# A change to a kernel

A Trainium2 kernel in raw Bass. Each change is traced through the code before it is run; then its result is given, and at the end why.

## The inputs

From the reference program:

~~~python
D_MODEL = 1024
BATCH = 1
SEQ = 512
DEPTH = 2
N_MIXERS = 4
D_FF = 2816
NORM_EPS = 1e-6
N_SUBLAYERS = 3
N_ADA = 3 * N_SUBLAYERS
POOL_WINDOWS = (2, 4, 8, 16)
POOL_GROUP = D_MODEL // len(POOL_WINDOWS)
POOL_MAX_W = max(POOL_WINDOWS)
FOX_HEADS = 16
FOX_HEAD_DIM = D_MODEL // FOX_HEADS
FOX_BLOCK = 128
S5_GROUP = 16
S5_GROUPS = D_MODEL // S5_GROUP
S5_STATE = 64
S5_DT_MIN = 1e-3
S5_DT_MAX = 1e-1
CONV_WIDTH = 3
LAYERS_PER_MIXER = tuple(len(range(m, DEPTH, N_MIXERS)) for m in range(N_MIXERS))
N_BRANCH = 4
BRANCH_WIDTH = 256
MLA_HEADS = 4
MLA_Q_LORA = 384
MLA_KV_LORA = 128
MLA_NOPE = 64
MLA_ROPE = 32
MLA_V = 64
FNET_GROUPS = 4
FNET_GROUP_DIM = 64
DIFF_HEADS = 4
DIFF_HEAD_DIM = 32
HGRN_HEADS = 4
HGRN_KEY_DIM = 64
HGRN_VAL_DIM = 64
HGRN_CHUNK = 64
D_FF_2 = -(-8 * D_MODEL // (3 * 256)) * 256
ROPE_THETA = 10000.0
Q_BLOCK = 128
EPS = 1e-6
IN_TOTAL = sum(IN_WIDTHS)
_drawn_inputs = setup_inputs
def setup_inputs(seed=0):
    out = dict(first_inputs(seed))
    for name, value in second_inputs(seed + 1).items():
        if name != "x":
            out[name + "_2"] = value
    return out
def setup_inputs(seed=0):
    import zlib
    import numpy as np
    out = dict(_drawn_inputs(seed))
    spreads = {}
    factors = {'norm_g': 3.896,
     'pool_scale': 3.194,
     'fox_q_gain': 8.0,
     'fox_k_gain': 8.0,
     'ln_mix_2': 3.004,
     'mla_g_qa_2': 8.0,
     'mla_g_kva_2': 8.0,
     'mla_g_qn_2': 8.0,
     'mla_g_kn_2': 8.0,
     'diff_g_qn_2': 8.0,
     'diff_g_kn_2': 8.0,
     'diff_g_sub_2': 33.15,
     'hgrn_g_on_2': 30.564,
     'ln_ffn_2': 4.047,
     'diff_lk2_2': 3.165}
    for name, (base, spread) in spreads.items():
        noise = np.random.default_rng([zlib.crc32(name.encode()), seed]).standard_normal(out[name].shape)
        drawn = base * np.exp(spread * noise) if base else spread * noise
        out[name] = jnp.asarray(drawn.astype(out[name].dtype))
    for name, factor in factors.items():
        out[name] = (out[name] * factor).astype(out[name].dtype)
    return out
~~~

## The kernel

This version passes the check below. Parts that the changes do not touch are left out, as marked.

~~~python
from contextlib import ExitStack
import numpy as np
import concourse.bass as bass
from concourse import mybir
F32 = mybir.dt.float32
F32R = mybir.dt.float32r
BF16 = mybir.dt.bfloat16
U8 = mybir.dt.uint8
ALU = mybir.AluOpType
ACT = mybir.ActivationFunctionType
AX = mybir.AxisListType
P = 128
S = 512
# ... lines 14 to 23 left out
ADA_COLS = 512
# ... lines 25 to 38 left out
VEC, NVEC = vec_columns()
# ... lines 40 to 48 left out
        self.vec = 0
        self.z = 0
        self.square = 0
        self.item = 0
# ... lines 53 to 55 left out
        self.qk = 0
        self.turn = 0
        self.split_o = 0
        self.part = 0
        self.rot = 0
# ... lines 61 to 65 left out
def build(nc, A, out):
    ctx = ExitStack()
    with ctx:
        def sem(name):
            return ctx.enter_context(nc.semaphore(name))
# ... lines 71 to 106 left out
        sg = at("sg", [P, 2 * S], F32, "pairs")
# ... lines 108 to 117 left out
        vec = small("vec", NVEC)
        consts = small("consts", NCONST)
        ident, ones, blk64, blk32, rot32, rot96, mask = (
# ... lines 121 to 125 left out
        sgain = small("sgain", 8)
# ... lines 127 to 140 left out
        bank = [ctx.enter_context(nc.psum_tensor(f"bank{i}", [P, S], F32)) for i in range(8)]
# ... lines 142 to 175 left out
        dve_chain = sem("dve_chain")
# ... lines 177 to 181 left out
        z_ready = sem("z_ready")
# ... lines 183 to 189 left out
        gln_ready = sem("gln_ready")
        grstd_ready = sem("grstd_ready")
        gnormed = sem("gnormed")
# ... lines 193 to 196 left out
        turned = sem("turned")
# ... lines 198 to 207 left out
        v_turned = sem("v_turned")
        v_ready = sem("v_ready")
        cum_ready = sem("cum_ready")
        part_done = sem("part_done")
        mix_loaded = [sem(f"mix_loaded{i}") for i in range(2)]
        rope_loaded = sem("rope_loaded")
# ... lines 214 to 219 stand in the diff
        split_ready = sem("split_ready")
        hinit_ready = sem("hinit_ready")
        hkeys_ready = sem("hkeys_ready")
        hfac_ready = sem("hfac_ready")
        hscored = sem("hscored")
        hcopied = sem("hcopied")
# ... lines 226 to 238 left out
        def chunk(t, i, n=1):
            if isinstance(i, int):
                return t[:, i * S:(i + n) * S]
            return t[:, bass.ds(i * S, n * S)]
# ... lines 243 to 264 left out
        def rbuf(i, rows):
            return chunk((sg, prod)[i % 4 // 2], i % 2)[0:rows]
        def wk(i, m=1):
            return work[:, i * S:(i + m) * S]
        def rk(i):
            return work_r[:, i * S:(i + 1) * S]
# ... lines 271 to 306 left out
        def fox_high(kind, c):
            return rk((FOX_QH if kind == "q" else FOX_KH) + c % 2)
        def fox_low(kind, c):
            return rk(FOX_AT[kind] + c % 2)
        fox_cum_parts = rk(FOX_CUM + 1)
# ... lines 312 to 316 left out
        def branch_out(e, c):
            first = 4 * ((e + 1) % 2)
            return chunk(o_parts, first + c), chunk(o_parts, first + 2 + c)
# ... lines 320 to 328 left out
        MLA_UQ, MLA_UKV, MLA_Q, MLA_K, MLA_V, MLA_P = 14, 17, 5, 9, 18, 20
        DIFF_V, DIFF_ROPE, DIFF_O, DIFF_P = 6, 8, 10, 12
        H_Q, H_I, H_F, H_G, H_V, H_K, H_B, H_T, H_SUM, H_OUT = 0, 2, 4, 8, 10, 12, 16, 20, 26, 12
        def ex(i, m=1):
            return extra[:, i * S:(i + m) * S]
        rope_m = (ex(4), ex(5))
        rope_d = (wk(DIFF_ROPE), wk(DIFF_ROPE + 1))
# ... lines 336 to 340 left out
            return range(0, 3), range(3, min(6, n_blocks)), range(min(6, n_blocks), n_blocks)
        def token_rows(first, t):
            return wk(first + t // 2)[:, (t % 2) * 256:(t % 2) * 256 + 256]
        def mla_norms(l):
            qa, kva = VEC["mla_g_qa"] + 3 * l, VEC["mla_g_kva"] + l
            return [dict(srcs=[wk(0), wk(1), wk(2)], ones=ones, rows=P, scale=1.0 / 384,
# ... lines 347 to 360 stand in the diff
            return dict(heads=heads, p=lambda h, a: wk(MLA_P + 4 * (h % 2), 4), pt=lambda kc: ex(kc),
                        split=lambda c: branch_out(1, c), plain=None)
        def diff_norms(l):
            kn = vec[:, VEC["diff_kn"] + l:VEC["diff_kn"] + l + 1]
            return [dict(srcs=[wk(c)], ones=blk32, rows=P, scale=1.0 / 32,
                         outs=[(wk(c), wk(c), sgain[:, 2:3] if c < 2 else kn)]) for c in range(4)]
        diff_hi = (rk(4), rk(5), extra_r[:, 4 * S:5 * S], extra_r[:, 5 * S:6 * S])
        diff_ropes = dict(chunks=[wk(c) for c in range(4)], splits=[(wk(c), diff_hi[c], rk(c)) for c in range(4)],
                         rot=rot32, cos=rope_d[0], sin=rope_d[1], rows=P)
        def diff_attention():
            def rows(m):
                return slice((m % 4) * 32, (m % 4) * 32 + 32)
            def parts_of(c, m):
                return diff_hi[c][rows(m)], rk(c)[rows(m)]
            heads = [dict(maps=[(parts_of(m // 4, m), parts_of(2 + m // 4, m)) for m in (2 * h, 2 * h + 1)],
                          v=[token_rows(DIFF_V, t)[:, h * 64:(h + 1) * 64] for t in range(TB)]) for h in range(4)]
            return dict(heads=heads, p=lambda h, a: wk(DIFF_P + 8 * (h % 2) + 4 * a, 4),
                        pt=lambda kc: ex(kc), split=None, plain=lambda c: wk(DIFF_O + c), neglam=neglam[:, 0:1])
        diff_sub_norms = [dict(srcs=[wk(DIFF_O + c)], ones=blk64, rows=P, scale=1.0 / 64,
                               outs=[(wk(DIFF_O + c), wk(DIFF_O + c), sgain[:, 3:4])]) for c in range(2)]
        def hgrn_norms(l):
            g = vec[:, VEC["hgrn_on"] + l:VEC["hgrn_on"] + l + 1]
            return [dict(srcs=[wk(H_OUT + c)], ones=blk64, rows=P, scale=1.0 / 64,
                         outs=[(wk(H_OUT + c), wk(H_OUT + c), g)]) for c in range(2)]
# ... lines 385 to 445 left out
        def _(sp):
            n = Tally()
            def load(src, rel, i=0, per=STAGES, shape=None):
# ... lines 449 to 455 left out
                sp.dma_start(dst, src.rearrange("(k p) c -> p k c", p=P)).then_inc(w_loaded[slot], 16)
            def ada_load(m, v, back=0):
# ... lines 458 to 465 left out
                src = rows[:, col:col + ADA_COLS] if isinstance(v, int) else rows[:, bass.ds(col, ADA_COLS)]
                sp.dma_start(ada_slot(m), src).then_inc(ada_loaded[m % ADA_SLOTS], 16)
            def ffn(i):
# ... lines 469 to 495 left out
                def step_out(j):
                    for c in range(12):
                        k0, k = DOWN_K[c % 3]
                        col = j * (4 * P) + (c // 3) * P
                        src = w_out[k0 * P:(k0 + k) * P]
# ... lines 501 to 509 left out
            def branch_load(l, f):
# ... lines 511 to 514 left out
                src = A["w_branch_2"][l, BRANCHES[f // DC]][:, d * P:(d + 1) * P]
                sp.dma_start(branch_slot(wb_raw, g).rearrange("p (k c) -> p k c", k=2),
                             src.rearrange("(k p) c -> p k c", p=P)).then_inc(wb_loaded[g % 2], 16)
            def load_tables(l):
                sp.wait_ge(x_written, DC * n.norm)
                for src, dst in [(A["dft_seq"][0], wk(FNET_SEQ, 4)), (A["dft_seq"][1], wk(FNET_SEQ + 4, 4)),
# ... lines 521 to 523 left out
                    sp.dma_start(dst, src.rearrange("(k p) c -> p k c", p=P)).then_inc(mix_loaded[l], 16)
                for i in range(2):
                    sp.dma_start(rope_m[i][0:96], A["rope_m"][i]).then_inc(mix_loaded[l], 16)
# ... lines 527 to 565 left out
        def _(pool):
            n = Tally()
            def add_squares():
                if n.norm == N_NORMS:
                    return
                for d in range(DC - 1):
                    e = (DC - 1) * n.norm + d
                    pool.wait_ge(sq_ready, n.xchunk + d + 1)
                    if d == 0:
                        if n.norm:
                            pool.wait_ge(stat_ready, n.norm)
                        nc.gpsimd.tensor_copy(ssum[:], chunk(sq, d % 2)).then_inc(ss_added, 1)
                    else:
                        pool.wait_ge(ss_added, e)
                        nc.gpsimd.tensor_tensor(ssum[:], ssum[:], chunk(sq, d % 2), ALU.add).then_inc(ss_added, 1)
# ... lines 581 to 593 left out
        def _(act):
            n = Tally()
            def convert(rel, i=0, per=STAGES):
# ... lines 597 to 606 left out
                nc.scalar.activation(weights(u, per * i)[0], stage[:, slot * WORDS:(slot + 1) * WORDS],
                                     ACT.Copy).then_inc(w_hi_ready, 1)
            def squares(d, i=0, per=0):
# ... lines 610 to 625 left out
                nc.scalar.activation(chunk(sq, d % 2), chunk(x, d + per * i), ACT.Square).then_inc(sq_ready, 1)
# ... lines 627 to 633 left out
            def shifted(high, k, shift):
# ... lines 635 to 643 left out
                nc.scalar.activation(high, chunk(sg, k % 2), ACT.Identity, bias=bias).then_inc(h_hi_ready, 1)
# ... lines 645 to 675 left out
            def split_high(ready, count, src, hi):
                act.wait_ge(ready, count)
                nc.scalar.activation(hi, src, ACT.Copy).then_inc(qk_hi_ready, 1)
# ... lines 679 to 707 left out
            def roots(items):
                table("natural_log_exp_and_others")
                for g in range(0, len(items), 4):
                    group = items[g:g + 4]
                    for k, it in enumerate(group):
                        n.square += len(it["srcs"])
                        act.wait_ge(gsum_done, n.square)
                        if n.item + k >= 4:
                            act.wait_ge(gnormed, n.item + k - 3)
# ... lines 717 to 719 left out
                    for k, it in enumerate(group):
                        r = rbuf(n.item + k, it["rows"])
                        act.wait_ge(gln_ready, n.item + k + 1)
                        nc.scalar.activation(r, r, ACT.Exp, scale=-0.5).then_inc(grstd_ready, 1)
                    n.item += len(group)
            def split_roped(r, first, last):
                for src, hi, _ in r["splits"][first:last]:
                    n.rot += 1
                    split_high(roped, n.rot, src, hi)
            def attention(at_, fills, tail=False):
                heads = at_["heads"]
                mp = len(heads[0]["maps"])
                def exps(h, blocks):
                    for k in blocks:
# ... lines 734 to 736 left out
                        if h >= 2 and k == 0:
                            act.wait_ge(turned, n.turn + 4 * (h - 1))
# ... lines 739 to 742 left out
                def copies(h, kcs):
                    for kc in kcs:
                        t = n.turn + 4 * h + kc
                        act.wait_ge(turned, t + 1)
                        if h >= 1:
                            act.wait_ge(head_done, n.head + h)
                        nc.scalar.activation(at_["pt"](kc)[:], TURNS[t % 2][:], ACT.Copy).then_inc(pt_ready[t % 2], 1)
                def output_high(h):
                    act.wait_ge(head_done, n.head + h + 1)
                    if at_["split"]:
                        dst, src = at_["split"](h // 2)[0], bank[3][:]
                    else:
                        dst, src = at_["plain"](h // 2)[:, 0:S // 2], bank[3][:, 0:S // 2]
                    nc.scalar.activation(dst, src, ACT.Copy).then_inc(o_hi_ready, 1)
# ... lines 757 to 785 left out
            def pool_mixer():
                act.dma_start(wk(POOL_BAND, 3)[:, 0:4 * (2 * P + 16)], A["pool_band"]).then_inc(band_loaded, 16)
                base = (n.norm - 1) * DC
                def turned(k):
                    act.wait_ge(h_turned, k + 1)
                    nc.scalar.activation(wk(POOL_T + k), bank[k % 2][:], ACT.Copy).then_inc(h_turned_copied, 1)
                def high(k):
                    act.wait_ge(pooled, k + 1)
                    nc.scalar.activation(chunk(h_hi, k), bank[2 + k % 2][:], ACT.Copy).then_inc(pooled_hi_ready, 1)
# ... lines 795 to 813 left out
            def fox():
                def evict(kind, c):
# ... lines 816 to 824 left out
                    nc.scalar.activation(dst[0:rows], fox_bank(kind, c)[0:rows, :], ACT.Copy).then_inc(z_ready, 1)
                    if rel:
                        convert(rel + 2)
                def inverse_root(kind, c):
                    item = 2 * c + (kind == "k")
                    act.wait_ge(gsum_done, item + 1)
                    if item >= 4:
                        act.wait_ge(gnormed, item - 3)
# ... lines 833 to 835 left out
                    act.wait_ge(gln_ready, item + 1)
                    nc.scalar.activation(r, r, ACT.Exp, scale=-0.5).then_inc(grstd_ready, 1)
                def high(kind, c):
                    act.wait_ge(gnormed, 2 * c + (kind == "k") + 1)
                    if c >= 2:
                        act.wait_ge(score_ready, 8 * (c - 1))
                    nc.scalar.activation(fox_high(kind, c), fox_raw(kind, c), ACT.Copy).then_inc(qk_hi_ready, 1)
                def turned_v(c):
                    act.wait_ge(v_turned, c + 1)
                    nc.scalar.activation(fox_raw("v", c), fox_bank("v", c)[:], ACT.Copy).then_inc(v_ready, 1)
# ... lines 846 to 855 left out
                def copies(c):
                    if c:
                        act.wait_ge(head_done, 2 * c)
                    for r in range(2):
                        act.wait_ge(fox_turned, 5 * c + r + 1)
                        nc.scalar.activation(fox_pt(0, r), fox_turns(0, r), ACT.Copy).then_inc(fox_pt_act, 1)
                    act.wait_ge(fox_turned, 5 * c + 5)
                    nc.scalar.activation(ex(2), bank[2][:], ACT.Copy).then_inc(fox_pt_act, 1)
                def split_out(c):
                    act.wait_ge(head_done, 2 * c + 2)
                    nc.scalar.activation(chunk(o_hi, c), bank[7][:], ACT.Copy).then_inc(o_hi_ready, 1)
# ... lines 867 to 912 left out
            def parts(dsts):
                for dst in dsts:
                    rows, cols = dst.shape
                    act.wait_ge(part_done, n.part + 1)
                    nc.scalar.activation(dst, bank[(n.z - n.zbase) % 4][0:rows, 0:cols], ACT.Copy) \
                        .then_inc(z_ready, 1)
                    n.part += 1
                    n.z += 1
            def splits(srcs, e):
                for c, src in enumerate(srcs):
                    nc.scalar.activation(branch_out(e, c)[0], src, ACT.Copy).then_inc(split_hi, 1)
                n.split += len(srcs)
            def recurrence(p):
                base = n.level // len(LEVELS)
                f = H_PASS[p]
                def keys(e):
# ... lines 929 to 934 left out
                    for half in range(2):
                        nc.scalar.activation(hv(h_turns(e), LEVELS[e])[:, :, half],
                                             hv(wk(H_K + 2 * half + p), LEVELS[e])[:, :, half], ACT.Copy)                             .then_inc(hkeys_ready, 1)
# ... lines 938 to 942 left out
                for e in range(MASKED, len(LEVELS)):
# ... lines 944 to 946 left out
                    for hp in range(2):
# ... lines 948 to 950 left out
                        if h < P:
                            own = h_own(p, hp)
                            got = bank[2 * (e % 3) + hp][:].rearrange("p (b c) -> p b c", b=TB)
                            for i in range(P // h):
                                rows, cols = slice(i * h, (i + 1) * h), slice((i ^ 1) * h, ((i ^ 1) + 1) * h)
                                nc.scalar.activation(own[rows, :, cols], got[rows, :, cols], ACT.Copy) \
                                    .then_inc(hcopied, 1)
                        else:
                            for c in range(TB):
                                run = c * P // h ^ 1
                                nc.scalar.activation(h_chunk(p, hp, c)[:, run * h:(run + 1) * h], h_bank(e, hp, c),
                                                     ACT.Copy).then_inc(hcopied, 1)
# ... lines 963 to 965 left out
                nc.scalar.activation(wk(H_OUT + p), bank[4][:], ACT.Copy).then_inc(hout_copied, 1)
            def mix(l):
# ... lines 968 to 975 left out
                parts([wk(FNET_A + t) for t in range(TB)])
                project("mla", 0, wk(0))
                parts([wk(FNET_O + c) for c in range(2)])
                act.wait_ge(z_ready, n.z)
                splits([wk(FNET_O + c) for c in range(2)], 0)
                for c in range(1, 4):
                    project("mla", c, wk(c))
                project("mla", 4, wk(4), 32)
# ... lines 984 to 998 stand in the diff
                    act.dma_start(rope_d[i], A["rope_d"][i]).then_inc(rope_loaded, 16)
                n.zbase = n.z
                for c in range(5):
                    project("diff", c, wk(c))
                roots(diff_norms(l)[0:2])
                project("diff", 5, wk(5))
                branch_high(DIFF_FILL)
                parts([token_rows(DIFF_V, t) for t in range(TB)])
                roots(diff_norms(l)[2:4])
                fill(DIFF_FILL)
                split_roped(diff_ropes, 0, 4)
# ... lines 1010 to 1015 left out
                act.wait_ge(gnormed, n.item)
                splits([wk(DIFF_O + c) for c in range(2)], 2)
# ... lines 1018 to 1023 left out
                parts([token_rows(H_V, t) for t in range(TB)])
# ... lines 1025 to 1030 left out
                splits([wk(H_OUT + c) for c in range(2)], 3)
                def merged_high(d):
                    act.wait_ge(merged_ready, (MERGES - DC) * (l + 1) - DC + d + 1)
                    nc.scalar.activation(chunk(m_hi, d), wk(MERGED + d), ACT.Copy, scale=0.5).then_inc(m_hi_ready, 1)
# ... lines 1035 to 1043 left out
            act.dma_start(vec[:], A["vec_table"]).then_inc(consts_loaded, 16)
            act.dma_start(consts[:], A["consts"]).then_inc(consts_loaded, 16)
            act.wait_ge(consts_loaded, 48)
            nc.scalar.activation(cond[:], vec[:, VEC["c"]:VEC["c"] + DC], ACT.Silu).then_inc(silu_c, 1)
            act.wait_ge(lb_steps, 1)
            nc.scalar.activation(lbw[:, 4:12], lbw[:, 4:12], ACT.Exp).then_inc(lb_steps, 1)
            for d in range(DC):
                act.wait_ge(x_in_t, d + 1)
                if d == DC - 1:
                    (first, rest), (t_first, t_rest) = halves(x, d), halves(bank[d % 4], 0)
                    nc.scalar.activation(first, t_first, ACT.Copy).then_inc(x_half, 1)
                    nc.scalar.activation(rest, t_rest, ACT.Copy).then_inc(x_written, 1)
                else:
                    nc.scalar.activation(chunk(x, d), bank[d % 4][:], ACT.Copy).then_inc(x_written, 1)
# ... lines 1058 to 1080 left out
        def _(dve):
            n = Tally()
            chain = [0]
            def link(ins):
                chain[0] += 1
                ins.then_inc(dve_chain, 1)
                dve.wait_ge(dve_chain, chain[0])
            def convert(rel, i=0, per=STAGES):
# ... lines 1089 to 1092 left out
                hi, lo = weights(u, per * i)
# ... lines 1094 to 1096 left out
            def ada_add(m, v=0):
# ... lines 1098 to 1102 left out
                if k == 0:
                    if not (isinstance(v, int) and n.vec == ADA_FIRST and v == 0):
                        dve.wait_ge(mod_summed, n.vec - ADA_FIRST + 1 + v)
# ... lines 1106 to 1110 left out
            def ada_finish(v=0):
                dve.wait_ge(mod_summed, n.vec - ADA_FIRST + v + 2)
# ... lines 1113 to 1116 left out
                nc.vector.tensor_tensor(dst, MODS[:, 0:DC], b, ALU.add).then_inc(mod_ready, 1)
            def norm(s):
# ... lines 1119 to 1129 left out
                def low(k):
# ... lines 1131 to 1137 left out
                    if k == 0:
                        for half, (lo, t, hi) in enumerate(zip(halves(h_lo, 0), halves(sg, 0), halves(h_hi, 0))):
                            dve.wait_ge((h_hi_half, h_hi_ready)[half], (n.norm, e)[half] + 1)
                            ins = nc.vector.scalar_tensor_tensor(lo, t, shift[:, 0:1], hi.bitcast(F32), ALU.add,
# ... lines 1142 to 1176 left out
            def residual(d, y, i=0, per=0):
# ... lines 1178 to 1183 left out
                nc.vector.scalar_tensor_tensor(chunk(x, d + per * i), y, cd, chunk(x, d + per * i),
                                               ALU.mult, ALU.add).then_inc(x_written, 1)
# ... lines 1186 to 1245 left out
            def split_low(src, hi, lo):
                dve.wait_ge(qk_hi_ready, n.qk + 1)
                nc.vector.tensor_tensor(lo, src, hi.bitcast(F32), ALU.subtract).then_inc(qk_ready, 1)
                n.qk += 1
# ... lines 1250 to 1256 left out
            def fill(f):
# ... lines 1258 to 1263 left out
                if f >= DC:
# ... lines 1265 to 1269 left out
                    nc.vector.tensor_tensor(m, m, gs[:], ALU.add).then_inc(merged_ready, 1)
# ... lines 1271 to 1276 left out
            def normalise(items):
                for it in items:
                    r = rbuf(n.item, it["rows"])
                    dve.wait_ge(grstd_ready, n.item + 1)
                    for dst, src, gn in it["outs"]:
                        ins = nc.vector.scalar_tensor_tensor(dst[0:it["rows"]], src[0:it["rows"]],
                                                             gn[0:it["rows"]], r, ALU.mult, ALU.mult)
                    ins.then_inc(gnormed, 1)
                    n.item += 1
            def attention(at_, fills, tail=False):
# ... lines 1287 to 1312 left out
                def output_low(h):
                    dve.wait_ge(o_hi_ready, n.opair + h // 2 + 1)
                    if at_["split"]:
                        hi, lo_ = at_["split"](h // 2)
                        ins = nc.vector.tensor_tensor(lo_, bank[3][:], hi.bitcast(F32), ALU.subtract)
# ... lines 1318 to 1335 left out
            def pool_mixer(s):
# ... lines 1337 to 1342 left out
                link(nc.vector.tensor_tensor(coef[:], coef[:], vec[:, VEC["pool_scale"]:VEC["pool_scale"] + DC],
# ... lines 1344 to 1354 left out
                n.unit += 4
            def splits(srcs, e):
                for c, src in enumerate(srcs):
                    dve.wait_ge(split_hi, n.split + c + 1)
                    hi, lo = branch_out(e, c)
                    nc.vector.tensor_tensor(lo, src, hi.bitcast(F32), ALU.subtract).then_inc(split_ready, 1)
                n.split += len(srcs)
            def ropes(r, first, last):
                for i in range(first, last):
                    xc, t = r["chunks"][i], chunk(sg, i % 2)[0:r["rows"]]
                    dve.wait_ge(rot_done, n.rot + 1)
                    link(nc.vector.tensor_tensor(t, bank[n.rot % 4][0:r["rows"], :], r["sin"], ALU.mult))
                    link(nc.vector.tensor_tensor(xc, xc, r["cos"], ALU.mult))
                    nc.vector.tensor_tensor(xc, xc, t, ALU.add).then_inc(roped, 1)
                    n.rot += 1
                    if i > first:
                        split_low(*r["splits"][i - 1])
                split_low(*r["splits"][last - 1])
            def layer_products(l):
                a = VEC["lam"] + 4 * l
                link(nc.vector.tensor_tensor(neglam[:, 0:1], vec[:, a:a + 1], vec[:, a + 1:a + 2], ALU.mult))
                nc.vector.tensor_tensor(neglam[:, 1:2], vec[:, a + 2:a + 3], vec[:, a + 3:a + 4], ALU.mult) \
                    .then_inc(lam_steps, 1)
            def layer_scalars(l):
                init = 0.8 - 0.6 * float(np.exp(-0.3 * l))
                for col, name, f in ((1, "mla_qn", 96.0 ** -0.5), (2, "diff_qn", 32.0 ** -0.5),
# ... lines 1381 to 1386 stand in the diff
                if l == 0:
                    link(nc.vector.memset(lb[:, 0:4], 0.0))
                    link(nc.vector.memset(lb[:, 4:8], 1.0))
                else:
                    link(nc.vector.tensor_tensor(lb[:, 0:4], lbw[:, 12:16], lbw[:, 4:8], ALU.mult))
                    link(nc.vector.tensor_scalar(lb[:, 4:8], lb[:, 0:4], -1.0, 1.0, ALU.mult, ALU.add))
            def gates(l):
                for c in range(4):
                    f = wk(H_F + c)
                    link(nc.vector.tensor_scalar(f, f, lb[:, 4 + c:5 + c], lb[:, c:c + 1], ALU.mult, ALU.add))
                link(nc.vector.tensor_scalar(wk(H_K, 4), wk(H_F, 4), -1.0, 1.0, ALU.mult, ALU.add))
            def totals(first, last):
                for h in LEVELS[first:last]:
                    runs = h_all_totals(h // 2).rearrange("p (n t) -> p n t", t=2)
                    link(nc.vector.tensor_tensor(h_all_totals(h), runs[:, :, 0], runs[:, :, 1], ALU.mult))
# ... lines 1402 to 1406 left out
            def recurrence(p):
                base = n.level // len(LEVELS)
                f = H_PASS[p]
                def longer(e):
# ... lines 1411 to 1415 left out
                    for chunk_, half, back in ((H_K, 0, 0), (H_K + 2, 1, 1), (H_B, 0, 1), (H_B + 2, 1, 0)):
                        if chunk_ == H_B:
                            dve.wait_ge(hscored, 2 * (n.level + e))
                        part = hv(wk(chunk_ + p), g)[:, :, half]
                        total = h_totals(2 * back + p, g).rearrange("p (n t) -> p n t", t=2)
                        other = total[:, :, 1 - half:2 - half].to_broadcast([P, S // (2 * g), g])
                        nc.vector.tensor_tensor(part, part, other, ALU.mult).then_inc(hfac_ready, 1)
# ... lines 1423 to 1442 left out
            def mix(l, s):
# ... lines 1444 to 1449 left out
                splits([wk(FNET_O + c) for c in range(2)], 0)
# ... lines 1451 to 1453 left out
                dve.wait_ge(z_ready, n.z + 2)
# ... lines 1455 to 1457 left out
                dve.wait_ge(z_ready, n.z + 3)
                square(latents, 2)
                square(compressed, 0)
                next_weights("mla", 4)
                n.z += 4
                dve.wait_ge(z_ready, n.z)
# ... lines 1464 to 1487 stand in the diff
                for c in range(4):
                    next_weights("diff", c)
                norms = diff_norms(l)
                dve.wait_ge(z_ready, n.z + 4)
                squares(norms[0:2])
                next_weights("diff", 4)
# ... lines 1494 to 1497 left out
                normalise(norms)
                dve.wait_ge(gnormed, n.item)
                dve.wait_ge(rope_loaded, 32 * (l + 1))
                ropes(diff_ropes, 0, 4)
# ... lines 1502 to 1507 left out
                normalise(diff_sub_norms)
                next_weights("hgrn", H_ORDER[0])
                splits([wk(DIFF_O + c) for c in range(2)], 2)
# ... lines 1511 to 1513 left out
                dve.wait_ge(z_ready, n.z)
                gates(l)
                next_weights("hgrn", H_ORDER[4])
                nc.vector.tensor_tensor(wk(H_SUM, 2), wk(H_K, 2), wk(H_K + 2, 2), ALU.add).then_inc(hinit_ready, 1)
# ... lines 1518 to 1523 left out
                dve.wait_ge(z_ready, n.z + 4)
# ... lines 1525 to 1535 left out
                dve.wait_ge(gnormed, n.item)
                dve.wait_ge(z_ready, n.z)
# ... lines 1538 to 1553 left out
            def fox(s):
                def low_weights(kind, c):
                    convert(fox_unit[kind, c] + 2)
                def squared(kind, c):
                    q = 2 * c + (kind == "k")
                    dve.wait_ge(z_ready, fox_unit[kind, c] + 1)
                    if q >= 2:
                        dve.wait_ge(gsum_done, q - 1)
                    src = fox_raw(kind, c)
                    nc.vector.tensor_tensor(chunk(sq, q % 2), src, src, ALU.mult).then_inc(gsq_ready, 1)
                def normed(kind, c):
                    item = 2 * c + (kind == "k")
                    dve.wait_ge(grstd_ready, item + 1)
                    gn = sgain[:, 0:1] if kind == "q" else vec[:, VEC["fox_k"]:VEC["fox_k"] + 1]
                    nc.vector.scalar_tensor_tensor(fox_raw(kind, c), fox_raw(kind, c), gn, rbuf(item, P), ALU.mult,
                                                   ALU.mult).then_inc(gnormed, 1)
                def low(src, hi, lo):
                    dve.wait_ge(qk_hi_ready, n.qk + 1)
                    nc.vector.tensor_tensor(lo, src, hi.bitcast(F32), ALU.subtract).then_inc(qk_ready, 1)
# ... lines 1573 to 1582 left out
                def normalise(c):
                    dve.wait_ge(exp_ready, 8 * c + 8)
                    link(nc.vector.reciprocal(rinv[:, 0:8], rsum[:, 0:8]))
                    for (b, r), _, _ in FOX_READS:
                        p = wk(FOX_P + 4 * r, 4)[:, b * S:b * S + (b + 1) * P]
                        col = r * 4 + b
                        nc.vector.tensor_scalar(p, p, rinv[:, col:col + 1], None, ALU.mult).then_inc(p_scaled, 1)
# ... lines 1590 to 1602 left out
                dve.wait_ge(z_ready, 1)
# ... lines 1604 to 1613 left out
                nc.vector.tensor_tensor_scan(cum, prod[0:16, S:2 * S], f, 0.0, ALU.mult, ALU.add).then_inc(cum_ready, 1)
# ... lines 1615 to 1678 left out
            for k in range(DC):
# ... lines 1680 to 1682 left out
                else:
                    dve.wait_ge(ada_first_added, k)
                    ins = nc.vector.scalar_tensor_tensor(ada_first_acc[:], ada_first[:, k], cond[:, k:k + 1],
# ... lines 1686 to 1711 left out
        def _(pe):
# ... lines 1713 to 1738 left out
            def ada_sum(v=0):
                pe.wait_ge(ada_added, (n.vec - ADA_FIRST + v + 1) * ADA_PER_VEC)
                pe.wait_ge(mod_ready, n.vec + v)
# ... lines 1742 to 1798 left out
            def free_bank():
                at_ = n.z - n.zbase
                if n.z:
                    pe.wait_ge(z_ready, n.z - 3 if at_ >= 4 else n.zbase)
# ... lines 1803 to 1813 left out
            def branch(l, f):
# ... lines 1815 to 1824 left out
                for c in range(2):
                    hi, lo = branch_out(f // DC, c)
# ... lines 1827 to 1838 left out
            def stat(it, a):
                rows, q = it["rows"], n.square
                pe.wait_ge(gsq_ready, q + 1)
                if a == 0 and n.item >= 2:
                    pe.wait_ge(gln_ready, n.item - 1)
# ... lines 1844 to 1848 left out
            def attention(at_, l, fills, tail=False):
# ... lines 1850 to 1866 left out
                def turn(h, kc):
# ... lines 1868 to 1873 left out
                    ins.then_inc(turned, 1)
# ... lines 1875 to 1970 left out
            def part(emit):
                emit(free_bank()).then_inc(part_done, 1)
                n.part += 1
            def ropes(r, first, last):
                for xc in r["chunks"][first:last]:
                    if n.rot >= 4:
                        pe.wait_ge(roped, n.rot - 3)
                    nc.tensor.matmul(bank[n.rot % 4][0:r["rows"], :], r["rot"], xc, start=True, stop=True) \
                        .then_inc(rot_done, 1)
                    n.rot += 1
                    n.qk += 1
# ... lines 1982 to 2028 left out
            def mix(l):
# ... lines 2030 to 2033 left out
                pe.wait_ge(z_ready, n.z)
                pe.wait_ge(mix_loaded[l], 16 * 6)
                for t in range(TB):
# ... lines 2037 to 2041 left out
                    part(emit)
                turned_in = n.z
                project("mla", 0)
                pe.wait_ge(z_ready, turned_in)
                for c in range(2):
                    def emit(b):
                        for m in range(2 * TB):
                            sin, t = m // TB, m % TB
                            ins = nc.tensor.matmul(b[:], wk(FNET_A + t)[:, c * 256 + sin * P:c * 256 + sin * P + P],
                                                   wk(FNET_SEQ + 4 * sin + t), start=m == 0, stop=m == 2 * TB - 1)
                        return ins
                    part(emit)
                for c in range(1, 4):
                    project("mla", c)
                latents, compressed = mla_norms(l)
                stat(latents, 0)
                stat(latents, 1)
                project("mla", 4, 32)
# ... lines 2060 to 2065 stand in the diff
                        for k in range(3):
                            ins = nc.tensor.matmul(b[0:96, :], w_uq[:, k, h * 96:(h + 1) * 96], wk(k), start=k == 0,
                                                   stop=k == 2)
                        return ins
                    part(emit)
                for h in range(4):
                    part(lambda b: nc.tensor.matmul(b[0:64, :], w_ukv[:, h * P:h * P + 64], wk(3), start=True,
# ... lines 2073 to 2078 left out
                for t in range(TB):
                    part(lambda b: nc.tensor.matmul(b[:, 0:256], wk(3)[:, t * P:(t + 1) * P], w_v, start=True,
                                                    stop=True))
                stats(heads[4:6])
                gate(MLA_FILL + 1, 2, 4)
                stats(heads[6:8])
                gate(MLA_FILL + 1, 4, DC)
                pe.wait_ge(z_ready, n.z)
                pe.wait_ge(gnormed, n.item - 4)
# ... lines 2088 to 2095 stand in the diff
                pe.wait_ge(qk_ready, n.qk)
                attention(mla_attention(), l, MLA_FILL + 4)
                n.zbase = n.z
                for c in range(5):
                    project("diff", c)
                norms = diff_norms(l)
                stats(norms[0:2])
                project("diff", 5)
                pe.wait_ge(z_ready, n.z)
# ... lines 2105 to 2107 left out
                pe.wait_ge(z_ready, n.z)
                pe.wait_ge(gnormed, n.item)
                ropes(diff_ropes, 0, 4)
# ... lines 2111 to 2113 left out
                pe.wait_ge(roped, n.rot)
                pe.wait_ge(qk_ready, n.qk)
# ... lines 2116 to 2122 left out
                pe.wait_ge(z_ready, n.z)
# ... lines 2124 to 2126 left out
                pe.wait_ge(z_ready, n.z)
# ... lines 2128 to 2138 left out
            def fox():
                def unit(kind, c, k0=0, k1=DC):
                    if k0 == 0:
                        if kind == "k":
                            pe.wait_ge(v_ready, c) if c else pe.wait_ge(z_ready, 1)
# ... lines 2144 to 2149 left out
                def stat(kind, c):
                    item = 2 * c + (kind == "k")
                    pe.wait_ge(gsq_ready, item + 1)
                    nc.tensor.matmul(fox_bank(kind, c)[:], blk64, chunk(sq, item % 2), start=True, stop=True) \
                        .then_inc(gsum_done, 1)
                def turn_v(c):
                    pe.wait_ge(z_ready, fox_unit["v", c] + 1)
# ... lines 2157 to 2318 left out
BRANCHES = (1, 0, 2, 3)
# ... lines 2320 to 2333 left out
        OWN_UNITS.add(sum(UNITS_OF[s_[0]] for s_ in STAGE_ORDER[:at_]) + 1)
# ... lines 2335 to 2358 left out
def constants():
# ... lines 2360 to 2368 left out
    rot = -1.0 * ((i[:, None] == i[None] + 16) & first[None]) + ((i[:, None] == i[None] - 16) & ~first[None])
    put("rot32", rot)
    rot96 = rot.copy()
# ... lines 2372 to 2387 left out
    cos, sin = np.tile(np.cos(ang), (2, 1)), np.tile(np.sin(ang), (2, 1))
    rope_m = np.stack([np.concatenate([np.ones((64, S)), cos]), np.concatenate([np.zeros((64, S)), sin])])
    rope_d = np.stack([np.tile(cos, (4, 1)), np.tile(sin, (4, 1))])
# ... lines 2391 to 2396 left out
def kernel(**inputs):
# ... lines 2398 to 2404 left out
    A = {name: nc.dram_tensor(f"in_{name}", a.shape, mybir.dt.from_np(a.dtype), kind="ExternalInput").ap()
# ... lines 2406 to 2410 left out
~~~

## The check

Each version is built for the chip and then run in the instruction-level simulator with its race detector on. The run must end, and the outputs must be finite and agree with the reference within bounds. A version can fail by a data race, a semaphore race, a deadlock, NaN or inf, wrong values, a read of memory that it has not written, or a refusal by the build. The simulator fills memory that was never written with NaN and refuses most reads of bytes that still belong to an earlier tile.

## Change 1, to the kernel above

~~~diff
--- before.py
+++ after.py
@@ -214,6 +214,9 @@
         lam_steps = sem("lam_steps")
         lb_steps = sem("lb_steps")
         kr_placed = sem("kr_placed")
+        kr_gained = sem("kr_gained")
+        kr_roped = sem("kr_roped")
+        kr_copied = sem("kr_copied")
         rot_done = sem("rot_done")
         roped = sem("roped")
         split_hi = sem("split_hi")
@@ -347,14 +350,14 @@
                          outs=[(wk(c), wk(c), vec[:, qa + c:qa + c + 1]) for c in range(3)]),
                     dict(srcs=[wk(3)], ones=ones, rows=P, scale=1.0 / P, outs=[(wk(3), wk(3), vec[:, kva:kva + 1])])]
         def mla_head_norms(l):
-            kn = vec[:, VEC["mla_kn"] + l:VEC["mla_kn"] + l + 1]
             return [dict(srcs=[wk(c)], ones=ones, rows=96, scale=1.0 / 96,
-                         outs=[(wk(c), wk(c), sgain[:, 1:2] if c < MLA_K else kn)])
+                         outs=[(wk(c), wk(c), sgain[:, 1:2] if c < MLA_K else sgain[:, 4:5])])
                     for c in list(range(MLA_Q, MLA_Q + 4)) + list(range(MLA_K, MLA_K + 4))]
-        mla_ropes = dict(chunks=[wk(c)[0:96] for c in list(range(MLA_Q, MLA_Q + 4)) + list(range(MLA_K, MLA_K + 4))],
-                         splits=[(wk(c)[0:96], rk(c - MLA_Q if c < MLA_K else 13 + c - MLA_K)[0:96], rk(c)[0:96])
-                                 for c in list(range(MLA_Q, MLA_Q + 4)) + list(range(MLA_K, MLA_K + 4))],
+        kr, kr_turned = wk(4)[64:96], wk(MLA_P)
+        mla_ropes = dict(chunks=[wk(MLA_Q + h)[0:96] for h in range(4)],
+                         splits=[(wk(MLA_Q + h)[0:96], rk(h)[0:96], rk(MLA_Q + h)[0:96]) for h in range(4)],
                          rot=rot96[0:96, 0:96], cos=rope_m[0][0:96], sin=rope_m[1][0:96], rows=96)
+        mla_keys = [(wk(MLA_K + h)[0:96], rk(13 + h)[0:96], rk(MLA_K + h)[0:96]) for h in range(4)]
         def mla_attention():
             heads = [dict(maps=[((rk(h)[0:96], rk(MLA_Q + h)[0:96]), (rk(13 + h)[0:96], rk(MLA_K + h)[0:96]))],
                           v=[token_rows(MLA_V, t)[:, h * 64:(h + 1) * 64] for t in range(TB)]) for h in range(4)]
@@ -984,15 +987,21 @@
                 branch_high(MLA_FILL)
                 roots(mla_norms(l))
                 fill(MLA_FILL)
+                parts([kr_turned[0:96]])
                 parts([wk(MLA_Q + h)[0:96] for h in range(4)])
                 parts([wk(MLA_K + h)[0:64] for h in range(4)])
                 roots(mla_head_norms(l)[0:4])
                 parts([token_rows(MLA_V, t) for t in range(TB)])
                 roots(mla_head_norms(l)[4:8])
+                act.wait_ge(kr_roped, l + 1)
+                for h in range(4):
+                    ins = nc.scalar.activation(wk(MLA_K + h)[64:96], kr, ACT.Copy)
+                ins.then_inc(kr_copied, 1)
                 fill(MLA_FILL + 1)
                 split_roped(mla_ropes, 0, 4)
+                for h, (src, hi, _) in enumerate(mla_keys):
+                    split_high(gnormed, n.item - 3 + h, src, hi)
                 fill(MLA_FILL + 2)
-                split_roped(mla_ropes, 4, 8)
                 fill(MLA_FILL + 3)
                 attention(mla_attention(), MLA_FILL + 4)
                 for i in range(2):
@@ -1381,6 +1390,9 @@
                                      (3, "diff_sub", 1.0 - init)):
                     link(nc.vector.tensor_scalar(sgain[:, col:col + 1], vec[:, VEC[name] + l:VEC[name] + l + 1], f,
                                                  None, ALU.mult))
+                kn = VEC["mla_kn"] + l
+                nc.vector.tensor_scalar(sgain[0:64, 4:5], vec[0:64, kn:kn + 1], 1.0, None, ALU.mult)
+                link(nc.vector.memset(sgain[64:96, 4:5], 1.0))
                 dve.wait_ge(lam_steps, 3 * l + 3)
                 link(nc.vector.tensor_tensor(neglam[:, 0:1], neglam[:, 3:4], neglam[:, 2:3], ALU.subtract))
                 link(nc.vector.tensor_scalar(neglam[:, 0:1], neglam[:, 0:1], -init, None, ALU.add))
@@ -1464,24 +1476,36 @@
                 for h in range(4):
                     ins = nc.vector.tensor_copy(wk(MLA_K + h)[64:96], wk(4)[0:32])
                 ins.then_inc(kr_placed, 1)
+                dve.wait_ge(kr_placed, l + 1)
+                kn = VEC["mla_kn"] + l
+                nc.vector.tensor_scalar(kr, wk(MLA_K)[64:96], vec[64:96, kn:kn + 1], None, ALU.mult) \
+                    .then_inc(kr_gained, 1)
                 branch_low(MLA_FILL)
                 normalise([latents, compressed])
                 fill(MLA_FILL)
+                dve.wait_ge(z_ready, n.z + 1)
+                dve.wait_ge(mix_loaded[l], 16 * 6)
+                t = kr_turned[64:96]
+                link(nc.vector.tensor_tensor(t, t, mla_ropes["sin"][64:96], ALU.mult))
+                link(nc.vector.tensor_tensor(kr, kr, mla_ropes["cos"][64:96], ALU.mult))
+                nc.vector.tensor_tensor(kr, kr, t, ALU.add).then_inc(kr_roped, 1)
+                n.z += 1
                 heads = mla_head_norms(l)
                 dve.wait_ge(z_ready, n.z + 4)
                 squares(heads[0:4])
                 dve.wait_ge(z_ready, n.z + 8)
-                dve.wait_ge(kr_placed, l + 1)
                 squares(heads[4:6])
                 normalise(heads[0:4])
                 squares(heads[6:8])
-                normalise(heads[4:8])
                 n.z += 12
                 dve.wait_ge(gnormed, n.item)
-                dve.wait_ge(mix_loaded[l], 16 * 6)
-                ropes(mla_ropes, 0, 4)
+                ropes(mla_ropes, 0, 2)
+                dve.wait_ge(kr_copied, l + 1)
+                normalise(heads[4:8])
                 fill(MLA_FILL + 1)
-                ropes(mla_ropes, 4, 8)
+                ropes(mla_ropes, 2, 4)
+                for key in mla_keys:
+                    split_low(*key)
                 fill(MLA_FILL + 2)
                 fill(MLA_FILL + 3)
                 attention(mla_attention(), MLA_FILL + 4)
@@ -2060,6 +2084,8 @@
                 stat(latents, 2)
                 stat(compressed, 0)
                 fill(l, MLA_FILL)
+                pe.wait_ge(kr_gained, l + 1)
+                part(lambda b: nc.tensor.matmul(b[0:96, :], rot96[64:96, 0:96], kr, start=True, stop=True))
                 pe.wait_ge(gnormed, n.item)
                 for h in range(4):
                     def emit(b):
@@ -2088,8 +2114,7 @@
                 ropes(mla_ropes, 0, 4)
                 branch(l, MLA_FILL + 1)
                 gate(MLA_FILL + 2)
-                pe.wait_ge(gnormed, n.item)
-                ropes(mla_ropes, 4, 8)
+                n.qk += 4
                 branch(l, MLA_FILL + 2)
                 fill(l, MLA_FILL + 3)
                 pe.wait_ge(roped, n.rot)
~~~

### Trace

1. The diff, hunk by hunk.
 - Three semaphores are added: `kr_gained`, `kr_roped`, `kr_copied`.
 - `mla_head_norms` uses `sgain[:, 4:5]` for the keys. `kr` is `wk(4)[64:96]` and `kr_turned` is `wk(20)`. `mla_ropes` shrinks from eight chunks to the four queries. `mla_keys` lists hi/lo targets `rk(13..16)` and `rk(9..12)`.
 - ACT evicts one more part into `kr_turned[0:96]`. After `roots(heads[4:8])` it copies `kr` into rows 64:96 of `wk(9..12)`, and it splits the keys after `gnormed`.
 - DVE builds `sgain` column 4.
 - DVE multiplies the gain into `kr`, ropes `kr` once, runs `ropes(mla_ropes, 0, 2)`, then waits `kr_copied`, then runs `normalise(heads[4:8])`, `fill`, `ropes(2, 4)` and the key splits.
 - PE emits one part, `rot96[64:96, 0:96]` against `kr`.
 - PE loses its `gnormed` wait and `ropes(4, 8)`, and gains `n.qk += 4`.

2. Gain column. `nc.vector.tensor_scalar(sgain[0:64, 4:5], ...)` and the memset of `sgain[64:96, 4:5]` cover rows 0:96, and `normalise` reads `gn[0:96]`. Every byte read is written. The memset goes through `link`, and DVE is strict FIFO by the Trainium skill's PSUM page, so the wait on the second write also covers the first. Closed.

3. First use of `kr`. Four copies fill `wk(9..12)[64:96]`, the last one increments `kr_placed`, and DVE waits for `l + 1`. The multiply then reads `wk(9)[64:96]` and `vec[64:96]` and writes `wk(4)[64:96]`. All start in quadrant 64. PE waits `kr_gained >= l + 1` before reading `kr`. Closed.

4. The new matmul. lhsT is `rot96[64:96, 0:96]` with K = 32 from partition 64. rhs is `kr`, K = 32 from partition 64, N = 512. The output is 96 rows of one bank. Both operands start on a legal row group, and 512 fp32 fill one bank exactly. `part` increments `part_done`, and ACT's `parts([kr_turned[0:96]])` takes the same place in the `n.z` sequence. DVE adds 1 and then 12. The counts agree: 1 + 4 + 4 + 4.

5. Roping `kr`. DVE waits `z_ready >= n.z + 1` and `mix_loaded[l] >= 96`, then `t = t*sin`, `kr = kr*cos`, both linked, and a final add increments `kr_roped`. The PE read of `kr` finished before `part_done`, hence before that `z_ready`. The values also hold: the gain goes in before the rotation, and the per-token reciprocal root multiplies afterwards, which commutes with the rotation along rows. Closed.

6. Could ACT overwrite rows 64:96 of `wk(9..12)` before DVE has squared the raw values? `kr_roped` alone comes before the squares. However, ACT's `roots(mla_head_norms(l)[4:8])` stands earlier on its queue and contains `act.wait_ge(gsum_done, n.square)` for each head. A sum needs `gsq_ready`, which DVE raises after the square. That line closes it.

7. Reciprocal-root buffers. Heads 4..7 are four consecutive items. `rbuf` returns `chunk((sg, prod)[i % 4 // 2], i % 2)`, so four consecutive items use all of sg 0, sg 1, prod 0 and prod 1, whatever the starting item. ACT writes them: `nc.scalar.activation(r, r, ACT.Exp, scale=-0.5).then_inc(grstd_ready, 1)`, in place over the value before it. DVE reads them in `normalise(heads[4:8])`.

8. What else touches `sg` at that time? DVE `ropes` has `t = chunk(sg, i % 2)[0:r["rows"]]` as scratch. In the old order `normalise(heads[4:8])` came before `ropes(mla_ropes, 0, 4)`, so its waits on `grstd_ready` put the scratch after the roots. In the new order `ropes(mla_ropes, 0, 2)` comes first. By hand: i = 0 writes `sg` columns 0:512, rows 0:96; i = 1 writes columns 512:1024. Two of the four live reciprocal roots sit in exactly those bytes.

9. Does anything order those DVE writes against ACT's Exp? Before the first t write DVE waits `gnormed >= n.item`, where `n.item` counts up to head 3, and then `rot_done >= n.rot + 1`. PE's rope matmuls wait `z_ready >= n.z` and `gnormed >= n.item - 4`, again head 3. ACT raises the last `z_ready` in `parts([token_rows(MLA_V, t) ...])`, which is before `roots(heads[4:8])` on its queue. No wait in this chain needs `gln_ready` or `grstd_ready` of heads 4..7. For its part, ACT's `roots` waits for `gnormed` of heads 0..3 and for `gsum_done`, neither of which comes from `ropes`. The first `split_low`, which waits for ACT's later split, stands after both t writes, and `kr_copied` is waited for only after `ropes(0, 2)`. So ACT's in-place Exp on `sg` and DVE's `tensor_tensor(t, ...)` on `sg` are unordered, both writing the same bytes.

10. Consequence for values. If the race were ignored, then with the roots finished first, `normalise` would multiply two key heads by the query's rotated-sine scratch instead of a reciprocal root. That is finite and wrong. With the scratch first, ACT could overwrite t between its write and the add.

11. Remaining places: deadlock. DVE's `split_low` in `ropes(0, 2)` needs ACT's `split_roped`, which follows `act.wait_ge(kr_roped, l + 1)` and `fill(MLA_FILL + 1)`. `kr_roped` is already raised. In the old version ACT's `fill(MLA_FILL + 1)` likewise preceded the splits that DVE needed before its own fill, so no new cycle appears from that. PE emits all four rotations before `branch(l, MLA_FILL + 1)`. For layer 1, n.rot is 8..11 and its waits `roped >= 5..8` are met by layer 0's diff ropes.

12. Key split counts. ACT waits `gnormed >= n.item - 3 + h`, which is one head at a time for heads 4..7. DVE consumes four `qk_hi_ready`, and PE's `n.qk` rises by 4 + 4. The counts agree. PE's dropped `gnormed` wait is covered by `pe.wait_ge(qk_ready, n.qk)` before the attention. The bodies of `fill`, `branch` and `gate` are left out, and nothing above rests on them.

13. Weighing. The single fault is the reordering that puts the rope scratch in `sg` ahead of the last read of the heads' reciprocal roots. The unordered ACT and DVE accesses exist on every schedule and are met as they execute, in layer 0. The wrong values would show only at the final comparison. The forecast is that the race detector stops the run on `sg`, with wrong values as the second possibility.

Verdict before the run: it fails with a data race (chance of passing: 4 in 100).

### Result

The version failed with a data race.

~~~text
RaceCondition: Single-core race (core 0)
WRITE(sg_64) without proper synchronization with prior op WRITE(sg_64) which is Activation instruction #912, but this WRITE is only synchronized with Activation instructions through #907.
Prior Instruction I-3899 : ACT Activation wait:S[gln_ready]>=25 out=[dt.float32@sg_64_set:[[1024, 96], [1, 512]]] in=[dt.float32@sg_64_set:[[1024, 96], [1, 512]], 0, -0.5, 0] func=ActivationFunctionType.Exp  update:S[grstd_ready]++1
Current Instruction I-8166 : DVE TensorTensor wait:S[rot_done]>=1 out=[dt.float32@sg_64_set:[[1024, 96], [1, 512]]] in=[dt.float32@bank0_set:[[512, 96], [1, 512]], dt.float32@extra_89_set+2560:[[3072, 96], [1, 512]]] op=AluOpType.mult  update:S[dve_chain]++1
~~~

## Trying a fix

Steps 8 and 9 found this fault: DVE I-8166, `ropes` scratch, overwrites `sg` rows 0:96, columns 0:512, unordered with ACT's Exp I-3899 (#912); DVE is synchronized only through #907. The key normalisation must precede that scratch, retaining `kr_copied`; the later `gnormed` wait then covers all eight heads.

~~~diff
--- before.py
+++ after.py
@@ -1499,8 +1499,8 @@
                 squares(heads[6:8])
                 n.z += 12
+                dve.wait_ge(kr_copied, l + 1)
+                normalise(heads[4:8])
                 dve.wait_ge(gnormed, n.item)
                 ropes(mla_ropes, 0, 2)
-                dve.wait_ge(kr_copied, l + 1)
-                normalise(heads[4:8])
                 fill(MLA_FILL + 1)
                 ropes(mla_ropes, 2, 4)
~~~

`normalise(heads[4:8])` waits for every key root and reads it before `ropes` reuses `sg`; the `gnormed` wait then covers those reads. The new early `kr_copied` wait needs ACT's key roots and `kr_roped`, both independent of the query ropes, so no cycle appears. Counts are unchanged. The remaining risk is a fault later in the run, likely in the left-out bodies or in the second layer's reuse of `wk(4)` and `wk(20)`. Chance of passing: 85 in 100.

The patched version passed the check.

The run confirms that restoring the order of normalisation before scratch removes the reported race, and that the rest of the change passes with it; the patched version was not run on a chip. The patch cures the fault: every key root is read before `sg` is reused. The try's "must" is wider than the fault: with the scratch left in `sg`, only the two roots that stand there have to be read first, and the patch puts all four first, as the old kernel did. It gives up the overlap of the first two query ropes with the key roots and their `kr_copied` wait. That no cycle appears leaned partly on the left-out `fill` and `gate`.

## Why change 1 failed

In the kernel before the change, the read of the roots came first on DVE and waited for ACT's last write of each, which protected the scratch. The rule is the message's, and the architecture page of the Trainium skill calls unsynced access to the same memory a real hazard. A chip is exposed too (not run): with the Exp first, `normalise` would read rope scratch as a root; with the write first, Exp could corrupt t.

The trace in hindsight. Steps 8 and 9 decided it. Step 9 is false in "No wait in this chain needs `gln_ready` or `grstd_ready` of heads 4..7". PE's `stat` has `pe.wait_ge(gln_ready, n.item - 1)`, and the stats of heads 4 to 7 precede the rope matmuls on PE's queue. If fox uses 16 items and the latent norms 2, these heads are items 22 to 25. With item 25 the wait is `gln_ready >= 24`, covering ACT's step before the Exp for items 22 and 23, heads 4 and 5. This likely explains "only synchronized with Activation instructions through #907". It covers no Exp of these heads: in `roots` the loop of Exps follows the loop that waits for all four sums. So the conclusion stands for the Exps of items 24 and 25, the two in `sg`. Step 11's view on deadlock leaned on the left-out `fill`; the patched version passed, but with `normalise(heads[4:8])` ahead of `ropes(mla_ropes, 0, 2)`, so it does not test change 1's own order for a deadlock. Step 12 is therefore false in "nothing above rests on them": step 11 rests on `fill`, and the chain of waits in step 9 passes PE's `gate(MLA_FILL + 1, 4, DC)`, whose body is left out.

To carry over. When a change moves a routine with shared scratch ahead of the consumer of another engine's results, list what is live in that scratch and find what orders the routine's write after the last write and the last read of it, or give the routine other scratch. Follow each wait on the path to the exact item it counts.
